# A change to a kernel

A Trainium2 kernel in raw Bass. Each change is traced through the code before it is run; then its result is given, and at the end why.

## The inputs

From the reference program:

~~~python
D_MODEL = 1024
BATCH = 1
SEQ = 512
DEPTH = 1
DEC_BATCH = 8
DEC_SEQ = 1
PAST_LEN = 4096
PAGE_SIZE = 128
W_SCONV = D_MODEL
K_SCONV = 3
W_CCONV = D_MODEL
K_CCONV = 31
D_IN_ALL = 3 * W_SCONV + 2 * W_CCONV + 2 * D_MODEL
N_EXPERTS = 64
TOP_K = 8
N_GROUPS = 8
TOPK_GROUPS = 4
D_EXPERT = D_MODEL // 4
D_SHARED = D_EXPERT
ROUTED_SCALE = 2.5
RMS_EPS = 1e-6
LN_EPS = 1e-5
kernel_name = "hybrid_gconv_conformer_moe_step"
_drawn_inputs = setup_inputs
def setup_inputs(seed: int = 0) -> dict:
    key = jax.random.key(seed)
    ks = list(jax.random.split(key, 40))
    nrm = lambda k, shape, s: jax.random.normal(k, shape, jnp.float32) * s
    L, D, E, F = DEPTH, D_MODEL, N_EXPERTS, D_EXPERT
    return {
        'x_prompt': nrm(ks[0], (BATCH, SEQ, D), 1.0),
        'x_sample': nrm(ks[1], (DEC_BATCH, DEC_SEQ, D), 1.0),
        'state_sconv': nrm(ks[2], (L, DEC_BATCH, K_SCONV - 1, W_SCONV), 1.0),
        'state_cconv': nrm(ks[3], (L, DEC_BATCH, K_CCONV - 1, W_CCONV), 0.5),
        'c_prompt': nrm(ks[4], (BATCH, D), 1.0),
        'c_sample': nrm(ks[5], (DEC_BATCH, D), 1.0),
        'w_ada': nrm(ks[6], (L, D, 6 * D), 0.5 * D ** -0.5),
        'b_ada': nrm(ks[7], (L, 6 * D), 0.02),
        'g_pre1': 1.0 + nrm(ks[8], (L, D), 0.02),
        'g_post1': 1.0 + nrm(ks[9], (L, D), 0.02),
        'g_pre2': 1.0 + nrm(ks[10], (L, D), 0.02),
        'g_post2': 1.0 + nrm(ks[11], (L, D), 0.02),
        'w_in': nrm(ks[12], (L, D, D_IN_ALL), D ** -0.5),
        'w_sconv': nrm(ks[13], (L, K_SCONV, W_SCONV), K_SCONV ** -0.5),
        'w_out_a': nrm(ks[14], (L, W_SCONV, D), W_SCONV ** -0.5),
        'w_cconv': nrm(ks[15], (L, K_CCONV, W_CCONV), K_CCONV ** -0.5),
        'b_cconv': nrm(ks[16], (L, W_CCONV), 0.02),
        'ln_g': 1.0 + nrm(ks[17], (L, W_CCONV), 0.02),
        'ln_b': nrm(ks[18], (L, W_CCONV), 0.02),
        'w_out_b': nrm(ks[19], (L, W_CCONV, D), W_CCONV ** -0.5),
        'b_out_b': nrm(ks[20], (L, D), 0.02),
        'w_o': nrm(ks[21], (L, D, D), D ** -0.5),
        'w_router': nrm(ks[22], (L, D, E), D ** -0.5),
        'e_bias': nrm(ks[23], (L, E), 0.01),
        'w1': nrm(ks[24], (L, E, D, F), D ** -0.5),
        'w3': nrm(ks[25], (L, E, D, F), D ** -0.5),
        'w2': nrm(ks[26], (L, E, F, D), F ** -0.5),
        'ws1': nrm(ks[27], (L, D, D_SHARED), D ** -0.5),
        'ws3': nrm(ks[28], (L, D, D_SHARED), D ** -0.5),
        'ws2': nrm(ks[29], (L, D_SHARED, D), D_SHARED ** -0.5),
    }
def setup_inputs(seed=0):
    import zlib
    import numpy as np
    out = dict(_drawn_inputs(seed))
    spreads = {}
    factors = {'g_post1': 3.122, 'g_post2': 8.0, 'ln_g': 5.758}
    for name, (base, spread) in spreads.items():
        noise = np.random.default_rng([zlib.crc32(name.encode()), seed]).standard_normal(out[name].shape)
        drawn = base * np.exp(spread * noise) if base else spread * noise
        out[name] = __import__('jax').numpy.asarray(drawn.astype(out[name].dtype))
    for name, factor in factors.items():
        out[name] = (out[name] * factor).astype(out[name].dtype)
    return out
~~~

## The kernel

This version passes the check below. Parts that the changes do not touch are left out, as marked.

~~~python
from contextlib import ExitStack
import concourse.bass as bass
from concourse import mybir
F32 = mybir.dt.float32
F32R = mybir.dt.float32r
F16 = mybir.dt.float16
I32 = mybir.dt.int32
U32 = mybir.dt.uint32
ALU = mybir.AluOpType
ACT = mybir.ActivationFunctionType
AX = mybir.AxisListType
ds = bass.ds
P = 128
# ... lines 14 to 23 left out
):
    D = x_prompt.shape[2]
    NP = x_prompt.shape[1]
# ... lines 27 to 29 left out
    C = D // P
    KS, KC = w_sconv.shape[1], w_cconv.shape[1]
    E, FE = w1.shape[1], w1.shape[3]
    TT = (T + P - 1) // P
    LAST = T - (TT - 1) * P
    TOPK, NG, TOPG = 8, 8, 4
    EG = E // NG
    NSEQ = NS + 1
    STRIP = P // 2
    STRIPS = (T * TOPK + E * (STRIP - 1)) // STRIP
    STEPS = (STRIPS + 3) // 4 * 2
    JOBS = STEPS + 2
    FT = FE // P
# ... lines 43 to 47 left out
    with ctx:
# ... lines 49 to 86 left out
        xT, hT, cv, va, mT = (region(n) for n in range(5))
# ... lines 88 to 107 left out
        RE = TT * E
# ... lines 109 to 112 left out
        eq, eqm = (xflat[:, o + n * TOPK * E:o + (n + 1) * TOPK * E].rearrange("p (k e) -> p k e", k=TOPK) for n in range(2))
# ... lines 114 to 118 left out
        sel, selm, repl = (xflat[:, o + n * RE:o + (n + 1) * RE].rearrange("p (i e) -> p i e", i=TT) for n in range(3))
# ... lines 120 to 133 left out
        ident = sb("ident", [P, P])
# ... lines 135 to 142 left out
        eactT = parts(("eactT", 256, F32))[0][:, :].rearrange("p (f s) -> p f s", f=2)
        vecs = sb("vecs", [P, NV])
        ada = sb("ada", [P, 6, C, NSEQ])
        sb("act_split_end", [P, 1024 - NV - 6 * C * NSEQ])
        ada4 = ada[:, :, :, :].rearrange("p a c s -> p (a c s)")[:, 2 * C * NSEQ:].rearrange("p (j n) -> p j n", j=C)
        stB = act5[:, 4 * R + 2 * D:4 * R + 2 * D + C * NS * (KC - 1)].rearrange("p (c n) -> p c n", c=C)
        assert 2 * D + C * NS * (KC - 1) <= R
        wide_n = [KC - 1 + NP, NS * KC, KS - 1 + NP, NS * KS, NS * KC]
# ... lines 151 to 160 left out
        rs = sb("rs", [P, T])
        tail = sb("tail", [P, C, 48])
        sflat = scr[:, :, :].rearrange("p n t -> p (n t)")
        one_of = act5[:, 2 * R + TT * D:2 * R + (2 * TT + 1) * D]
# ... lines 165 to 171 stand in the diff
        fold2 = tail[:, :, :].rearrange("p c n -> p (c n)")[:, 256:256 + E]
        w13 = [w6[:, a:a + 4096].rearrange("p (m n) -> p m n", m=2) for a in slot_at]
        w2raw = [w6[:, a + 4096:a + 6144].rearrange("p (k n) -> p k n", k=FT) for a in slot_at]
        ws13 = ring[:, 0, 0:4096].rearrange("p (m n) -> p m n", m=2)
        tailrows = rflat[0:48, ROWS0:ROWS0 + D]
        s1 = sb("s1", [P, C, NSEQ])
        smp = sb("smp", [P, C, NS])
        ebias = sb("ebias", [P, E])
        iot = sb("iot", [P, P])
        tokp1 = sb("tokp1", [P, TT])
# ... lines 182 to 185 left out
        mask16 = sb("mask16", [P, TT, E], F16)
        def s8(n):
            return sm[:, n, :].rearrange("p (i k) -> p i k", k=8)
        gates = sb("gates", [P, TT, TOPK])
        idxT = sb("idxT", [P, JOBS], I32)
        rowT = sb("rowT", [P, JOBS], I32)
        table = sb("table", [1, 5, E], I32)
        first_at, steps_of, used_by, half_of, few = (table[:, n, :] for n in range(5))
# ... lines 194 to 196 left out
        ps = ctx.enter_context(nc.psum_tensor("ps", [P, 8, 512], F32))
# ... lines 198 to 208 left out
        dve_step = sem("dve_step")
        pool_step = sem("pool_step")
        names = ("w_hi w_lo ada_row arow_done ada_T h_dve va_hi_act va_lo_pool h_lo_dve cv_lo_dve m_lo_dve sg_done ain_done acs_done abs_done glu_done ada2_done u_done v_done va_done "
                 "pa_chain pool_chain "
                 "vecs_pe vecs_act cT_pe cT_act xT_pe xT_act xs_pe xs_act xsq_act xstat_pe xrt_act stB_pe stB_act csilu_act "
                 "s1_dve xn_dve h_act h_s_dve tails_pe tailrows_act p2_dve g2_pe G2_act "
# ... lines 215 to 221 stand in the diff
        S = {n: sem(n) for n in names}
        rows_out = [sem(f"rows_out{b}") for b in range(2)]
        xg_in = sem("xg_in")
        y_out = [sem(f"y_out{b}") for b in range(2)]
# ... lines 226 to 229 left out
        def flat(ap):
            return ap.rearrange("p c t -> p (c t)")
# ... lines 232 to 234 left out
        def _(sp):
# ... lines 236 to 241 left out
            def passed():
                sp.sem_inc(S["passed"], 1)
            with sp.Fori(0, C // 2) as it:
                def ada_chunk(s):
                    chunk = sp.snap(it * 1024 + (s * 512 + 2 * D), min_val=2 * D, max_val=6 * D - 512)
# ... lines 247 to 250 left out
                for jj in range(2):
                    j = it * 2 + jj
                    for i, a in enumerate((4, 3, 0, 2, 1, 5, 6)):
# ... lines 254 to 256 left out
                        passed()
# ... lines 258 to 278 left out
                sp.dma_start(w2raw[slot],
                             w2[0, ds(e, 1), :, :].rearrange("a (k p) n -> p (a k) n", p=P)).then_inc(w2_in[slot], 16)
            for e in range(3):
# ... lines 282 to 287 stand in the diff
            sp.wait_ge(rows_out[0], 16 * 3)
            sp.wait_ge(rows_out[1], 16 * 2)
            up_weights(4, 5)
            down_weights(4, 5)
            sp.wait_ge(S["sh_mm"], 2 * FT)
# ... lines 293 to 295 left out
            def refill(e, before, u):
                slot = (u + 1) % DEEP
                steps = sp.value_load(used_by[0:1, ds(before, 1)], min_val=1, max_val=STEPS)
                sp.wait_ge(S["ex3"], steps)
                passed()
                up_weights(e, slot)
                sp.wait_ge(S["ex_y"], steps + 1)
                passed()
# ... lines 304 to 310 left out
            steps = sp.value_load(used_by[0:1, E - 4:E - 3], min_val=1, max_val=STEPS)
            sp.wait_ge(S["ex_y"], steps + 1)
            passed()
            sp.dma_start(x1back[:, 0:TT - 1, :], x1_dram[0:NP, :].rearrange("(i p) d -> p i d", p=P)).then_inc(spill, 16)
            sp.dma_start(x1back[0:LAST, TT - 1, :], x1_dram[NP:T, :]).then_inc(spill, 16)
            steps = sp.value_load(used_by[0:1, E - 3:E - 2], min_val=1, max_val=STEPS)
            sp.wait_ge(S["ex_y"], steps + 1)
# ... lines 318 to 348 left out
        def _(pool):
            n_step = [0]
            def link(ins):
                n_step[0] += 1
                ins.then_inc(pool_step, 1)
                pool.wait_ge(pool_step, n_step[0])
            for n in ("glu_done", "u_done", "va_done", "acs_done", "abs_done", "ain_done", "ada2_done", "v_done",
                      "m_done", "t_cp", "ex_yd", "ex_y"):
                pool.sem_inc(S[n], 1)
            pool.sem_inc(S["w_lo"], NU)
            pool.sem_inc(S["g_done"], 2)
            pool.sem_inc(S["m_chain"], 4)
            pool.sem_inc(S["yb_free"], 3)
# ... lines 362 to 389 left out
            pool.tensor_scalar(valid[:, :], tokp1[:, :], T + 0.5, None, ALU.is_lt).then_inc(consts, 1)
            pool.wait_ge(S["vecs_act"], 1)
            def split_lo(n, raw_slot, b):
                pool.wait_ge(S["w_hi"], n + 1)
                pool.tensor_tensor(wsplit[:, b, 1], raw[raw_slot], wsplit[:, b, 0], ALU.subtract).then_inc(S["w_lo"], 1)
# ... lines 395 to 398 left out
            def va_rest(c):
                pool.wait_ge(S["va_hi_act"], c + 1)
                pool.tensor_tensor(va_lo[:, c, :], va[:, c, :], va_hi[:, c, :], ALU.subtract).then_inc(S["va_lo_pool"], 1)
            split_lo(0, 0, 0)
            split_lo(1, 1, 1)
            with pool.Fori(0, C // 2) as it:
                for jj in range(2):
                    j = it * 2 + jj
                    for i in range(NU):
                        f = NU * jj + i
                        split_lo(it * 14 + (f + 2), (i + 2) % NU, f % 2)
                        if i == 3:
# ... lines 411 to 413 left out
                            pool.tensor_tensor(up[:, KS - 1:], acs[:, 0:NP], ain[:, 0:NP], ALU.mult).then_inc(S["pool_chain"], 1)
                            pool.tensor_tensor(us[:, :, KS - 1], acs[:, NP:T], ain[:, NP:T], ALU.mult).then_inc(S["pool_chain"], 1)
# ... lines 416 to 419 left out
                            pool.tensor_copy(tail[:, ds(j, 1), 38:40].rearrange("p a n -> p (a n)"), up[:, NP:NP + 2]).then_inc(S["pool_chain"], 1)
# ... lines 421 to 424 left out
                        if jj == 1 and i in (2, 3, 4, 6):
                            with pool.If(it > C // 2 - 2):
                                for c in {2: (0, 1), 3: (2, 3), 4: (4, 5), 6: (6, 7)}[i]:
                                    va_rest(c)
            for n in range(58, 80):
                split_lo(n, (n - 56) % 4, n % 2)
# ... lines 431 to 437 stand in the diff
            last_row, last_y = pool.alloc_register("last_row"), pool.alloc_register("last_y")
            pool.reg_mov(last_row, T - 1)
            pool.reg_mov(last_y, T * TOPK - 1)
            def wait_here():
                pool.sem_inc(S["passed"], 1)
            def gather(p, u):
                pool.tensor_copy(gidx[:, u:u + 1], idxT[:, ds(p, 1)]).then_inc(S["gcopy"], 1)
                pool.wait_ge(S["gcopy"], p + 1)
                wait_here()
                pool.indirect_dma_start(out=xg, out_offset=None, in_=h2_rows,
                                        in_offset=bass.IndirectOffsetOnAxis(ap=gidx[:, u:u + 1], axis=0),
                                        bounds_check=last_row, oob_is_err=False).then_inc(xg_in, 16)
            def scatter(p, u):
                pool.wait_ge(S["ex_yd"], p + 3)
                pool.tensor_copy(sidx[:, u:u + 1], rowT[:, ds(p, 1)]).then_inc(S["scopy"], 1)
                pool.wait_ge(S["scopy"], p + 1)
                wait_here()
                pool.indirect_dma_start(out=y_rows, out_offset=bass.IndirectOffsetOnAxis(ap=sidx[:, u:u + 1], axis=0),
                                        in_=yb[:, u, :], in_offset=None,
                                        bounds_check=last_y, oob_is_err=False).then_inc(y_out[u], 16)
            def rows_gone(u, gone):
                pool.wait_ge(y_out[u], gone)
                pool.sem_inc(S["yb_free"], 1)
            def step(it, u, gone, first=False):
                p = it * 2 + u
                pool.wait_ge(S["exT"], p * 2 + 2)
                gather(p + 1, 1 - u)
                if not first or it > 0:
                    scatter(p - 2, u)
                if not first or p > 2:
                    rows_gone(1 - u, gone + 16 * u)
            gather(0, 0)
            shared_gated(1)
            pool.wait_ge(S["table_dve"], 1)
            more = pool.value_load(few[0:1, 1:2], min_val=E // 4 - 2, max_val=STEPS // 2 - 2)
            for it in range(2):
                for u in range(2):
                    step(it, u, 0, True)
# ... lines 476 to 487 stand in the diff
            def mark(ins, name):
                ins.then_inc(S[name], 1)
            act.dma_start(c_tok[0:1, :], c_prompt).then_inc(crow_in, 16)
# ... lines 491 to 508 left out
            act.dma_start(ebias[:, :], e_bias.to_broadcast([P, E])).then_inc(late_in, 16)
            for c in range(C):
                act.wait_ge(S["xT_pe"], c + 1)
                mark(act.activation(xT[:, c, 0:NP], ps[:, c % 4, 0:NP], ACT.Copy), "xT_act")
# ... lines 513 to 530 left out
            def split_hi(raw_slot, b, loads):
                act.wait_ge(w_raw[raw_slot], loads)
                act.activation(wsplit[:, b, 0], raw[raw_slot], ACT.Copy).then_inc(S["w_hi"], 1)
# ... lines 534 to 545 left out
            def va_split(c):
                act.wait_ge(S["va_done"], c + 2)
                act.activation(va_hi[:, c, :], va[:, c, :], ACT.Copy).then_inc(S["va_hi_act"], 1)
# ... lines 549 to 552 left out
            def ada_rows(row, before):
                act.wait_ge(S["ada_row"], row)
                act.wait_ge(S["ada_T"], before)
                act.activation(arow[:, 0:512], ps[:, 4, :], ACT.Copy).then_inc(S["arow_done"], 1)
            with act.Fori(0, C // 2) as it:
                for jj in range(2):
                    j = it * 2 + jj
                    for i in range(NU):
                        f = NU * jj + i
                        bank = 2 * (f % 2)
# ... lines 563 to 601 left out
            def silu(j):
                act.wait_ge(S["ln_dve"], j + 1)
                for dst in (s_hi, cv):
                    ins = act.activation(dst[:, j, :], cv[:, j, :], ACT.Silu, bias=vecs[:, V_LB + j:V_LB + j + 1],
                                         scale=vecs[:, V_LG + j:V_LG + j + 1])
# ... lines 607 to 642 left out
            for j in range(C):
# ... lines 644 to 647 left out
                for h, (a, b) in enumerate(half):
                    ins = act.activation(tT[:, j, a:b], ps[:, q + h, 0:HT], ACT.Copy)
# ... lines 650 to 664 left out
            def x1_rows(i):
                n, b = (P if i < TT - 1 else LAST), (0, 2, 6, 0, 2)[i]
                act.wait_ge(S["x1t_T"], i + 1)
                act.activation(x1tok[0:n, i, :], ps[0:n, b:b + 2, :].rearrange("p b n -> p (b n)"), ACT.Copy).then_inc(S["x1t_done"], 1)
                act.wait_ge(S["x1t_done"], i + 1)
# ... lines 670 to 676 stand in the diff
            act.wait_ge(S["logits_pe"], 1)
            for h, (a, b) in enumerate(half):
                mark(act.activation(sg[:, a:b], ps[:, 4 + h, 0:HT], ACT.Copy), "lt_act")
            act.wait_ge(S["logits_pe"], 2)
# ... lines 681 to 683 left out
            preload(ACT.Silu)
            for i in range(3, TT):
                n = P if i < TT - 1 else LAST
                act.wait_ge(S["x1t_dve"], i - 2)
                act.dma_start(x1_dram[i * P:i * P + n, :], x1tok[0:n, i, :]).then_inc(spill, 16)
            def h2_rows_out(i):
# ... lines 690 to 693 left out
                act.activation(hx[0:n, i % 2, :], ps[0:n, 4:6, :].rearrange("p b n -> p (b n)"), ACT.Copy).then_inc(S["hx_done"], 1)
                act.wait_ge(S["hx_done"], i + 1)
                act.dma_start(h2_rows[i * P:i * P + n, :], hx[0:n, i % 2, :]).then_inc(rows_out[i % 2], 16)
            def shared_gate(f):
                act.wait_ge(S["sh_mm"], 2 * f + 1)
                if f == 1:
                    act.wait_ge(S["sh_act"], 1)
                for h, (a, b) in enumerate(half):
                    ins = act.activation(sg[:, a:b], ps[:, h, 0:HT], ACT.Silu)
                ins.then_inc(S["sh_ev"], 1)
            def shared_value(f):
                act.wait_ge(S["sh_mm"], 2 * f + 2)
                for h, (a, b) in enumerate(half):
                    ins = act.activation(rs[:, a:b], ps[:, 2 + h, 0:HT], ACT.Copy)
                ins.then_inc(S["sh_ev"], 1)
            h2_rows_out(0)
            h2_rows_out(1)
# ... lines 711 to 718 stand in the diff
                act.wait_ge(S["exT"], done)
                act.activation(flat(xe[:, 0:4, :]), ps[:, 0, :], ACT.Copy).then_inc(S["xe_act"], 1)
            def evict(p, u):
                act.wait_ge(S["ex_y"], p + 1)
                act.wait_ge(S["yb_free"], p + 1)
                act.activation(yb[:, 1 - u, :], ps[:, 4:6, :].rearrange("p b n -> p (b n)"), ACT.Copy).then_inc(S["ex_yd"], 1)
            first_rows(1)
# ... lines 726 to 741 stand in the diff
            mark(act.activation(G2, ps[:, 0:2, :].rearrange("p b n -> p (b n)"), ACT.Copy), "G2_act")
            mark(act.activation(G2s, ps[0:NS, 2:4, :].rearrange("p b n -> p (b n)"), ACT.Copy), "G2_act")
            def diagonals(n):
                if n >= 3:
                    act.wait_ge(S["stat_mm"], 3 * C + n - 1)
                for k in range(4):
                    ins = act.activation(diag[:, n % 2, k, :], ident[:, :], ACT.Copy, scale=gates[:, order[n], k:k + 1])
# ... lines 749 to 751 left out
            for n in range(TT):
# ... lines 753 to 759 left out
                act.activation(red[0:rows, 2:3], red[0:rows, 1:2], ACT.Sqrt, bias=eps[0:rows, 0:1], scale=1.0 / D).then_inc(S["fin_rt"], 1)
        @block.vector
        def _(dve):
            counts = {}
            def link(ins, name=None, wait=True):
                key = name or "dve_step"
                counts[key] = counts.get(key, 0) + 1
                ins.then_inc(S[name] if name else dve_step, 1)
                if wait:
                    dve.wait_ge(S[name] if name else dve_step, counts[key])
            tt, ts, stt = dve.tensor_tensor, dve.tensor_scalar, dve.scalar_tensor_tensor
            def bc(ap, n):
                return ap.unsqueeze(len(ap.shape)).to_broadcast(list(ap.shape) + [n])
            dve.wait_ge(S["xrt_act"], 2)
            link(dve.reciprocal(rs[:, :], rs[:, :]))
            for c in range(C):
                link(tt(hT[:, c, :], xT[:, c, :], rs[:, :], ALU.mult), "xn_dve", wait=False)
# ... lines 777 to 784 left out
            tt(h_hi[:, :, NP:T], smp[:, :, :], ada[:, 0, :, 1:NSEQ], ALU.add).then_inc(S["h_s_dve"], 1)
            tt(hT[:, :, NP:T], smp[:, :, :], ada[:, 0, :, 1:NSEQ], ALU.add).then_inc(S["h_s_dve"], 1)
            for c in range(C + 2):
                if c < C:
                    ts(hT[:, c, 0:NP], hT[:, c, 0:NP], s1[:, c, 0:1], ada[:, 0, c, 0:1], ALU.mult, ALU.add).then_inc(S["h_dve"], 1)
                if c == 2:
                    dve.wait_ge(S["h_s_dve"], 2)
                if c >= 2:
                    dve.wait_ge(S["h_act"], c - 1)
                    tt(h_lo[:, c - 2, :], hT[:, c - 2, :], h_hi[:, c - 2, :], ALU.subtract).then_inc(S["h_lo_dve"], 1)
# ... lines 795 to 797 left out
            with dve.Fori(0, C // 2) as it:
                for jj in range(2):
# ... lines 800 to 814 left out
                    tt(glus[:, :, KC - 1], ps[:, q + 1, NP - HT:HT], sg[:, NP:T], ALU.mult).then_inc(S["glu_done"], 1)
# ... lines 816 to 822 left out
                    for k in range(2, KC):
# ... lines 824 to 841 left out
                        elif k == 24:
                            dve.tensor_reduce(vv[:, NP:T], tmps[:, :, 0:KS], AX.X, ALU.add).then_inc(S["v_done"], 1)
# ... lines 844 to 854 left out
            tt(ada[:, 5], ada[:, 5], bc(vecs[:, V_POST2:V_POST2 + C], NSEQ), ALU.mult).then_inc(S["p2_dve"], 1)
# ... lines 856 to 860 left out
            def cv_rest(c):
                dve.wait_ge(S["s_act"], c + 1)
                tt(cv_lo[:, c, :], cv[:, c, :], s_hi[:, c, :], ALU.subtract).then_inc(S["cv_lo_dve"], 1)
# ... lines 864 to 871 left out
            for j in range(C):
                link(tt(cv[:, j, :], cv[:, j, :], rs[:, :], ALU.mult), "ln_dve", wait=False)
# ... lines 874 to 883 left out
            with dve.Fori(0, 2) as it:
                for jj in range(4):
# ... lines 886 to 896 left out
                    tt(m_lo[:, ds(j, 1), :].rearrange("p a t -> p (a t)"), mj, hj, ALU.subtract).then_inc(S["m_lo_dve"], 1)
            dve.wait_ge(S["tailrows_act"], 1)
            tt(fold2, ident[:, 0:E], ident[:, E:2 * E], ALU.add).then_inc(S["p2_dve"], 1)
            link(tt(ada[:, 2], ada[:, 2], bc(vecs[:, V_POST1:V_POST1 + C], NSEQ), ALU.mult))
            link(stt(out=s1[:, :, :], in0=ada[:, 4], scalar=1.0, in1=bc(vecs[:, V_PRE2:V_PRE2 + C], NSEQ),
# ... lines 902 to 904 left out
            link(tt(smp[:, :, :], tT[:, :, NP:T], ada[:, 2, :, 1:NSEQ], ALU.mult))
            link(tt(tT[:, :, NP:T], smp[:, :, :], rs[:, NP:T].unsqueeze(1).to_broadcast([P, C, NS]), ALU.mult))
            for c in range(C + 1):
                if c < C:
                    stt(out=tT[:, c, 0:NP], in0=tT[:, c, 0:NP], scalar=ada[:, 2, c, 0:1], in1=rs[:, 0:NP],
# ... lines 910 to 914 left out
            link(dve.reciprocal(rs[:, :], rs[:, :]))
            link(tt(smp[:, :, :], xT[:, :, NP:T], rs[:, NP:T].unsqueeze(1).to_broadcast([P, C, NS]), ALU.mult))
            link(tt(smp[:, :, :], smp[:, :, :], s1[:, :, 1:NSEQ], ALU.mult))
# ... lines 918 to 928 stand in the diff
            strip_i = e64[:, 5, :].bitcast(I32)
            first_strip = red[:, 0:1]
            link(dve.memset(one64, 1.0))
            dve.wait_ge(S["score_s_act"], 2)
            dve.wait_ge(late_in, 32)
            link(tt(sel, score, ebias[:, :].unsqueeze(1).to_broadcast([P, TT, E]), ALU.add))
            gs, g8, gi, gm, gneg, t8, wk8, wsum, wk9, val8 = (s8(n) for n in range(10))
# ... lines 936 to 938 left out
            top = eq
            for i in range(TT):
                for q in range(NG):
                    link(dve.max(out=top[:, q, 8 * i:8 * i + 8], in_=sel[:, i, q * EG:(q + 1) * EG]),
                         wait=(i == TT - 1 and q == NG - 1))
            tops = top[:, :, 0:8 * TT].rearrange("p q (i r) -> p i q r", r=8)
            link(tt(gs, tops[:, :, :, 0], tops[:, :, :, 1], ALU.add))
            for i in range(TT):
                link(dve.max(out=g8[:, i, :], in_=gs[:, i, :]), wait=(i == TT - 1))
            link(dve.memset(g8[:, :, TOPG:8], -2 * NEG))
            for i in range(TT):
                link(dve.match_replace(out=gm[:, i, :], in_to_replace=g8[:, i, :], in_values=gs[:, i, :], imm_value=2 * NEG),
                     wait=(i == TT - 1))
            link(ts(gneg, gm, 1.5 * NEG, NEG, ALU.is_gt, ALU.mult))
            link(tt(selm.rearrange("p i (g q) -> p (i g) q", g=NG), sel.rearrange("p i (g q) -> p (i g) q", g=NG),
                    bc(gneg.rearrange("p i g -> p (i g)"), EG), ALU.add))
            for i in range(TT):
                link(dve.max(out=t8[:, i, :], in_=selm[:, i, :]), wait=(i == TT - 1))
            for i in range(TT):
                link(dve.match_replace(out=repl[:, i, :], in_to_replace=t8[:, i, :], in_values=selm[:, i, :], imm_value=2 * NEG),
                     wait=(i == TT - 1))
            link(stt(out=mask16[:, :, :], in0=repl, scalar=1.5 * NEG, in1=bc(valid[:, :], E), op0=ALU.is_le, op1=ALU.mult), "mask_dve")
            def each(ap):
                return ap.unsqueeze(1).to_broadcast([P, TT, E])
# ... lines 963 to 965 left out
            link(ts(strip_i, cnt_ps, STRIP - 1.0, None, ALU.add))
            link(ts(strip_i, strip_i, 6, None, ALU.logical_shift_right))
            link(ts(strips, strip_i, 1.0, float(STRIP), ALU.max, ALU.mult))
            link(dve.tensor_tensor_scan(out=incl, data0=one64, data1=strips, initial=0.0, op0=ALU.mult, op1=ALU.add))
            link(stt(out=base1, in0=incl, scalar=1.0, in1=strips, op0=ALU.add, op1=ALU.subtract))
            link(tt(tmpr, rank_ps, each(base1), ALU.add))
            link(tt(place_of, tmpr, mask16[:, :, :], ALU.mult))
            for i in range(TT):
                link(dve.max(out=val8[:, i, :], in_=place_of[:, i, :]), wait=(i == TT - 1))
            link(ts(place, val8, -1.0, None, ALU.add))
            link(ts(row_i, place, P - 1, None, ALU.bitwise_and))
            link(dve.tensor_copy(g8, row_i))
# ... lines 978 to 1005 stand in the diff
            turn_of, beyond = strip_i[0:1, :], below[0:1, :]
            first = ps[0:1, 6, 3 * P:4 * P].rearrange("a (p two) -> a p two", two=2)[:, :, 0]
            link(ts(turn_of, first, 1.0, 43.0, ALU.add, ALU.mult))
            link(ts(turn_of, turn_of, 8, None, ALU.logical_shift_right))
            link(stt(out=beyond, in0=turn_of, scalar=-float(DEEP), in1=first, op0=ALU.mult, op1=ALU.add))
            link(ts(one64[0:1, :], beyond, RING - 1.5, 2.0 * R, ALU.is_gt, ALU.mult))
            link(ts(beyond, beyond, 1.0, float(SLOT), ALU.add, ALU.mult))
# ... lines 1013 to 1015 left out
            def token_tile(i, u):
                n = [(0, 3)[u]]
                eight = wsum[:, 1, :]
                def chain(ins, wait=True):
                    n[0] += 1
                    ins.then_inc(S["late_chain"], 1)
                    if wait:
# ... lines 1023 to 1025 left out
                def of_all(ap):
                    return at(ap).unsqueeze(1).to_broadcast([P, TOPK, E])
                if u > 0:
                    dve.wait_ge(S["late_chain"], i * LA + n[0])
                if u == 0:
                    chain(tt(eq, of_all(place_of), bc(at(val8), E), ALU.is_equal))
                    chain(tt(eqm, eq, of_all(score), ALU.mult))
                    chain(dve.tensor_reduce(eight, eqm, AX.X, ALU.add), wait=False)
                else:
                    chain(dve.tensor_reduce(wsum[:, 0, 0:1], eight, AX.X, ALU.add))
                    chain(dve.reciprocal(wsum[:, 0, 1:2], wsum[:, 0, 0:1]))
                    chain(tt(eight, eight, wsum[:, 0, 1:2].to_broadcast([P, TOPK]), ALU.mult))
                    chain(ts(at(gates), eight, ROUTED_SCALE, None, ALU.mult), wait=False)
            def second_rows(done):
                dve.wait_ge(S["exT"], done)
# ... lines 1041 to 1046 stand in the diff
                    with dve.If(it < TT):
                        tile = dve.snap(tile_no, min_val=0, max_val=TT - 1)
# ... lines 1049 to 1058 stand in the diff
                acc = accb[n % 2][0:rows, :]
                if n >= 2:
                    dve.wait_ge(rows_out[n % 2], 16 * (n // 2 + 3 - n % 2))
                if n == 0:
                    dve.wait_ge(smp_in, 48)
                    link(ts(acc, ysmp[0], gates[0:rows, i, 0:1], None, ALU.mult))
                    for k in range(1, TOPK):
                        link(stt(out=acc, in0=ysmp[k], scalar=gates[0:rows, i, k:k + 1], in1=acc, op0=ALU.mult, op1=ALU.add))
                else:
                    b, loads = 2 * ((n - 1) % 2) + 1, 16 * ((n - 1) // 2 + 1)
                    dve.wait_ge(yk_in[b][0], loads)
                    link(ts(acc, yk[b][:, 0, :], gates[:, i, 4:5], None, ALU.mult))
                    for k in range(5, TOPK):
                        if k == 6:
                            dve.wait_ge(yk_in[b][1], loads)
                        link(stt(out=acc, in0=yk[b][:, k - 4, :], scalar=gates[:, i, k:k + 1], in1=acc, op0=ALU.mult, op1=ALU.add))
# ... lines 1075 to 1085 left out
        def _(pe):
            def mark(ins, name):
                ins.then_inc(S[name], 1)
            mm, tr = pe.matmul, pe.transpose
# ... lines 1090 to 1233 left out
            for i in range(TT):
                n = P if i < TT - 1 else LAST
                b = (0, 2, 6, 0, 2)[i]
                if i >= 3:
                    pe.wait_ge(S["x1t_done"], i - 2)
                elif i == 2:
                    pe.wait_ge(S["lrt_act"], 4)
                for c in range(C):
                    ins = tr(ps[0:n, b + c // 4, (c % 4) * P:(c % 4 + 1) * P], xT[:, c, i * P:i * P + n], ident[:, :])
                ins.then_inc(S["x1t_T"], 1)
# ... lines 1244 to 1250 stand in the diff
            mark(ins, "logits_pe")
            pe.wait_ge(S["lt_act"], 2)
            pe.wait_ge(S["x1t_done"], 3)
            pe.wait_ge(S["p2_dve"], 2)
            for i in range(TT):
                n = P if i < TT - 1 else LAST
                ins = mm(ps[0:n, 6, i * E:(i + 1) * E], sg[:, i * P:i * P + n], fold2, start=True, stop=True)
            mark(ins, "logits_pe")
            def h2_T(i):
# ... lines 1260 to 1262 left out
                for c in range(C):
                    ins = tr(ps[0:n, 4 + c // 4, (c % 4) * P:(c % 4 + 1) * P], hT[:, c, i * P:i * P + n], ident[:, :])
                ins.then_inc(S["hx_T"], 1)
            def shared_up(f, m, h):
                w = ws13[:, m].rearrange("p (k n) -> p k n", k=C)[:, :, f * P:(f + 1) * P]
                a, b = half[h]
                for k in range(C):
                    ins = mm(ps[:, 2 * m + h, 0:HT], w[:, k, :], hT[:, k, a:b], start=(k == 0), stop=(k == C - 1))
                if h == 1:
                    ins.then_inc(S["sh_mm"], 1)
            h2_T(0)
            pe.wait_ge(w_late, 16 * C + 32)
            pe.wait_ge(S["x1t_done"], 3)
            pe.wait_ge(S["x1t_dve"], TT - 3)
# ... lines 1277 to 1280 left out
            for i in range(TT):
                for q in range(i):
                    mm(ps[:, 6, i * E:(i + 1) * E], ones16[:, :], mask16[:, q, :], start=(q == 0), stop=False)
                mm(ps[:, 6, i * E:(i + 1) * E], upper[:, :], mask16[:, i, :], start=(i == 0), stop=True)
            for i in range(TT):
                ins = mm(ps[:, 6, RE:RE + E], ones16[:, :], mask16[:, i, :], start=(i == 0), stop=(i == TT - 1))
# ... lines 1287 to 1291 left out
            h2_T(4)
            pe.wait_ge(S["sh_ev"], 1)
            shared_up(1, 0, 0)
# ... lines 1295 to 1300 stand in the diff
            ins.then_inc(S["idx_mm"], 1)
            pe.wait_ge(S["es_dve"], 1)
            mm(ps[0:1, 6, 3 * P:4 * P], red[:, 0:1], ident[:, :], start=True, stop=True).then_inc(S["es_pe"], 1)
            pe.wait_ge(S["sh_ev"], 2)
            shared_up(1, 1, 0)
            shared_up(1, 1, 1)
            pe.wait_ge(S["sh_ev"], 3)
            def rows_T(h):
                v = xg.rearrange("s (m c) -> s c m", c=C)
                for c in range(4 * h, 4 * h + 4):
                    ins = tr(ps[:, h, (c % 4) * P:(c % 4 + 1) * P], v[:, c, :], ident[:, :])
                return ins
            def up_product(bank, w):
                for k in range(C):
                    for a in range(2):
# ... lines 1316 to 1331 stand in the diff
            rows_T(1).then_inc(S["exT"], 1)
            pe.wait_ge(S["sh_ev"], 4)
            pe.wait_ge(S["table_dve"], 1)
            at_step = pe.alloc_register("step_pe")
            pe.reg_mov(at_step, 0)
            def expert(e, u, turn):
                slot = (u + 1) % DEEP
                steps = pe.value_load(steps_of[0:1, ds(e, 1)], min_val=0, max_val=STEPS)
                pe.wait_ge(w_big[slot], turn * 32 + (48 if slot < RING else 32))
                pe.wait_ge(w2_in[slot], turn * 16 + 16)
                with pe.If(steps > 0):
                    with pe.Fori(0, steps) as n:
                        p = pe.snap(at_step, min_val=0, max_val=STEPS - 1)
                        at_slot = pe.value_load(first_at[0:1, ds(p, 1)], min_val=0, max_val=slot_at[DEEP - 1])
                        up = [[t.rearrange("p (k n) -> p k n", k=C)
                               for t in (w6[:, ds(at_slot + m * 2048, 2048)], w13[slot][:, m])] for m in range(2)]
                        down = [w6[:, ds(at_slot + 4096, 2048)].rearrange("p (k n) -> p k n", k=FT), w2raw[slot]]
                        pe.wait_ge(S["xe_act"], p + 1)
                        pe.wait_ge(S["xe_dve"], p + 1)
                        up_product(2, up[0]).then_inc(S["ex1"], 1)
# ... lines 1352 to 1370 stand in the diff
                f = (4, 6, 0, 2, 4)[n]
                for h in range(2):
                    for k in range(FT):
# ... lines 1374 to 1384 stand in the diff
            for h in range(2):
                ins = mm(ps[0:NS, 2 + h, :], ident[0:NSEQ, 1:NSEQ], grow[:, h * 512:(h + 1) * 512], start=True, stop=True)
            mark(ins, "g2_pe")
# ... lines 1388 to 1390 left out
            for n in range(1, TT):
# ... lines 1392 to 1396 left out
                for k in range(4):
                    if k % 2 == 0:
                        pe.wait_ge(yk_in[b][k // 2], loads)
                    for h in range(2):
                        ins = mm(ps[:, f + h, :], diag[:, n % 2, k, :], yk[b][:, k, h * 512:(h + 1) * 512],
# ... lines 1402 to 1424 left out
~~~

## The check

Each version is built for the chip and then run in the instruction-level simulator with its race detector on. The run must end, and the outputs must be finite and agree with the reference within bounds. A version can fail by a data race, a semaphore race, a deadlock, NaN or inf, wrong values, a read of memory that it has not written, or a refusal by the build. The simulator fills memory that was never written with NaN and refuses most reads of bytes that still belong to an earlier tile.

## Change 1, to the kernel above

~~~diff
--- before.py
+++ after.py
@@ -165,7 +165,7 @@
         NA, NB = TOPK * P // 2, TOPK * JOBS
         oneA = one_of[:, 0:TT * NA].bitcast(F16).rearrange("p (i k n) -> p i k n", i=TT, k=TOPK)
         oneB = one_of[:, TT * NA:TT * (NA + NB)].bitcast(F16).rearrange("p (i k a n) -> p i k a n", i=TT, k=TOPK, a=2)
-        oneE = eqm.rearrange("p k e -> p (k e)")[:, 0:NB // 2].bitcast(F16).rearrange("p (k n) -> p k n", k=TOPK)
+        oneEs = [t.rearrange("p k e -> p (k e)")[:, 0:NB // 2].bitcast(F16).rearrange("p (k n) -> p k n", k=TOPK) for t in (eq, eqm)]
         assert TT * (NA + NB) <= TT * D + 160
         xg = sflat[:, 0:D]
         esil, eact = sg[:, 0:256], rs[:, 0:256]
@@ -215,7 +215,7 @@
                  "mean_pe cen_dve lrt_act ln_dve s_act x1_dve x1n_dve h2_act h2_s_dve logits_pe "
                  "lt_act score0_dve score_s_act mask_dve rank_pe idx_dve table_dve late_chain t_dve "
                  "g_done m_done m_chain t_cp stat_mm sqd idx_ab idx_mm hx_T hx_done "
-                 "x1t_T x1t_done x1t_dve sh_mm sh_ev sh_act "
+                 "x1t_T x1t_done x1t_dve h2_dve oneE_dve token_act turn_pool sh_mm sh_ev sh_act "
                  "exT xe_act xe_dve ex1 ex3 ex_sil ex_mul exA ea_act "
                  "ex_y ex_yd gcopy scopy passed yb_free es_dve es_pe y_there "
                  "diag_act yacc fin_sq fin_rt fin_out").split()
@@ -282,6 +282,7 @@
                 up_weights(e, e + 1)
                 down_weights(e, e + 1)
             sp.wait_ge(S["idx_mm"], 1)
+            sp.wait_ge(xg_in, 16)
             sp.wait_ge(spill, 16 * TT)
             up_weights(3, 4)
             down_weights(3, 4)
@@ -431,7 +432,15 @@
             def shared_gated(f):
                 pool.wait_ge(S["sh_ev"], 2 * f + 2)
                 pool.tensor_tensor(scr[:, 2 + f, :], sg[:, :], rs[:, :], ALU.mult).then_inc(S["sh_act"], 1)
+            def turn(i):
+                pool.wait_ge(S["oneE_dve"], i + 1)
+                pool.tensor_tensor(oneB[:, i, :, 1, :], oneEs[i % 2], iot[:, 0:TOPK].unsqueeze(2).to_broadcast([P, TOPK, JOBS]), ALU.mult
+                                   ).then_inc(S["turn_pool"], 1)
+            for i in range(3):
+                turn(i)
             shared_gated(0)
+            for i in range(3, TT):
+                turn(i)
             pool.wait_ge(rows_out[0], 16 * 3)
             pool.wait_ge(rows_out[1], 16 * 2)
             pool.wait_ge(S["idx_dve"], 1)
@@ -476,12 +485,26 @@
             with pool.Fori(0, more) as it:
                 for u in range(2):
                     step(it + 2, u, it * 16 + 16)
-            scatter(more * 2 + 2, 0)
-            rows_gone(1, more * 16 + 16)
-            scatter(more * 2 + 3, 1)
-            for b in range(2):
-                pool.wait_ge(y_out[b], more * 16 + 32)
+            odd = pool.value_load(few[0:1, 3:4], min_val=0, max_val=1)
+            with pool.If(odd > 0):
+                p = more * 2 + 4
+                pool.wait_ge(S["exT"], p * 2 + 2)
+                gather(p + 1, 1)
+                scatter(p - 2, 0)
+                rows_gone(1, more * 16 + 16)
+                scatter(p - 1, 1)
+                rows_gone(0, more * 16 + 32)
+                scatter(p, 0)
+                pool.wait_ge(y_out[0], more * 16 + 48)
                 wait_here()
+            with pool.If(odd < 1):
+                scatter(more * 2 + 2, 0)
+                rows_gone(1, more * 16 + 16)
+                scatter(more * 2 + 3, 1)
+                pool.wait_ge(y_out[0], more * 16 + 32)
+                wait_here()
+            pool.wait_ge(y_out[1], more * 16 + 32)
+            wait_here()
             pool.sem_inc(S["y_there"], 1)
         @block.scalar
         def _(act):
@@ -670,7 +693,7 @@
                 act.dma_start(x1_dram[i * P:i * P + n, :], x1tok[0:n, i, :]).then_inc(spill, 16)
             for i in range(3):
                 x1_rows(i)
-            for c in range(C):
+            for c in range(C - 2):
                 act.wait_ge(S["x1n_dve"], c + 1)
                 mark(act.activation(hT[:, c, 0:NP], hT[:, c, 0:NP], ACT.Identity, bias=ada[:, 3, c, 0:1],
                                     scale=s1[:, c, 0:1]), "h2_act")
@@ -711,8 +734,15 @@
             shared_gate(0)
             h2_rows_out(2)
             h2_rows_out(3)
+            def token(i):
+                act.wait_ge(S["oneE_dve"], i + 1)
+                act.activation(oneB[:, i, :, 0, :], oneEs[i % 2], ACT.Copy, scale=tokp1[:, i:i + 1]).then_inc(S["token_act"], 1)
+            token(0)
             shared_value(0)
+            token(1)
             h2_rows_out(4)
+            for i in range(2, TT):
+                token(i)
             shared_gate(1)
             shared_value(1)
             def first_rows(done):
@@ -726,16 +756,25 @@
             act.wait_ge(S["sh_act"], 2)
             act.wait_ge(S["table_dve"], 1)
             pairs = act.value_load(few[0:1, 0:1], min_val=E // 4, max_val=STEPS // 2)
+            odd = act.value_load(few[0:1, 3:4], min_val=0, max_val=1)
+            def one_pass(p, u):
+                evict(p, u)
+                act.wait_ge(S["ex1"], p + 1)
+                act.activation(esil, ps[:, 2, 0:256], ACT.Silu).then_inc(S["ex_sil"], 1)
+                for f in range(FT):
+                    act.wait_ge(S["exA"], p * 2 + (f + 1))
+                    act.activation(eactT[:, f, :], ps[:, 6 + f, 0:P], ACT.Copy).then_inc(S["ea_act"], 1)
+                first_rows(p * 2 + 3)
             with act.Fori(0, pairs) as it:
                 for u in range(2):
-                    p = it * 2 + u
-                    evict(p, u)
-                    act.wait_ge(S["ex1"], p + 1)
-                    act.activation(esil, ps[:, 2, 0:256], ACT.Silu).then_inc(S["ex_sil"], 1)
-                    act.wait_ge(S["exA"], p + 1)
-                    act.activation(flat(eactT), ps[:, 6, 0:256], ACT.Copy).then_inc(S["ea_act"], 1)
-                    first_rows(p * 2 + 3)
-            evict(pairs * 2, 0)
+                    one_pass(it * 2 + u, u)
+            with act.If(odd > 0):
+                one_pass(pairs * 2, 0)
+                evict(pairs * 2 + 1, 1)
+                act.sem_inc(S["passed"], 1)
+            with act.If(odd < 1):
+                evict(pairs * 2, 0)
+                act.sem_inc(S["passed"], 1)
             preload(ACT.Sqrt)
             act.wait_ge(S["late_chain"], LA * TT)
             act.wait_ge(S["g2_pe"], 1)
@@ -918,11 +957,13 @@
             link(tt(hT[:, :, NP:T], smp[:, :, :], ada[:, 3, :, 1:NSEQ], ALU.add), "h2_s_dve")
             for c in range(C):
                 link(tt(hT[:, c, 0:NP], xT[:, c, 0:NP], rs[:, 0:NP], ALU.mult), "x1n_dve", wait=False)
+            dve.wait_ge(S["x1n_dve"], C)
+            for c in range(C - 2, C):
+                ts(hT[:, c, 0:NP], hT[:, c, 0:NP], s1[:, c, 0:1], ada[:, 3, c, 0:1], ALU.mult, ALU.add).then_inc(S["h2_dve"], 1)
             for i in range(3, TT):
                 n, b = (P if i < TT - 1 else LAST), (0, 2, 6, 0, 2)[i]
                 dve.wait_ge(S["x1t_T"], i + 1)
                 dve.tensor_copy(x1tok[0:n, i, :], ps[0:n, b:b + 2, :].rearrange("p b n -> p (b n)")).then_inc(S["x1t_dve"], 1)
-            dve.wait_ge(S["x1n_dve"], C)
             dve.wait_ge(S["x1t_T"], TT)
             link(dve.memset(score[:, TT - 1, :], 0.5), "score0_dve")
             strips, incl, base1, one64, below = (e64[:, n, :] for n in range(5))
@@ -978,28 +1019,30 @@
             link(ts(row_i, place, 7, None, ALU.logical_shift_right))
             link(dve.tensor_copy(gi, row_i))
             for i in range(TT):
-                link(tt(oneE, iot[:, 0:JOBS].unsqueeze(1).to_broadcast([P, TOPK, JOBS]), bc(gi[:, i, :], JOBS), ALU.is_equal))
-                ts(oneB[:, i, :, 0, :], oneE, tokp1[:, i:i + 1], None, ALU.mult)
-                link(tt(oneB[:, i, :, 1, :], oneE, bc(iot[:, 0:TOPK], JOBS), ALU.mult), wait=False)
+                if i >= 2:
+                    dve.wait_ge(S["token_act"], i - 1)
+                    dve.wait_ge(S["turn_pool"], i - 1)
+                tt(oneEs[i % 2], iot[:, 0:JOBS].unsqueeze(1).to_broadcast([P, TOPK, JOBS]), bc(gi[:, i, :], JOBS), ALU.is_equal).then_inc(S["oneE_dve"], 1)
                 tt(oneA[:, i], iot[:, :].unsqueeze(1).to_broadcast([P, TOPK, P]), bc(g8[:, i, :], P), ALU.is_equal).then_inc(S["idx_ab"], 1)
-                dve.wait_ge(dve_step, counts["dve_step"])
             link(ts(below, incl, 1.0 / STRIP, slotid[:, 0:1], ALU.mult, ALU.is_le))
             link(dve.tensor_reduce(first_strip, below, AX.X, ALU.add))
             link(ts(first_strip, first_strip, E - 1.0, None, ALU.min), "es_dve")
             dve.wait_ge(S["idx_mm"], 1)
             link(ts(idxT[:, :], ps[:, 7, 0:JOBS], -1.0, None, ALU.add), "idx_dve")
-            unused = eq.rearrange("p k e -> p (k e)")[:, 0:JOBS]
+            unused = sel.rearrange("p i e -> p (i e)")[:, 0:JOBS]
             link(ts(unused, ps[:, 7, 0:JOBS], 0.5, 1e6, ALU.is_lt, ALU.mult), wait=False)
             link(ts(half_of, incl[0:1, :], 1.0 / STRIP, None, ALU.mult), wait=False)
             link(ts(used_by, incl[0:1, :], 1.0 / STRIP, 1.0, ALU.mult, ALU.add), wait=False)
-            link(ts(few, incl[0:1, E - 1:E].to_broadcast([1, E]), 1.0 / STRIP, 3.0, ALU.mult, ALU.add))
+            link(ts(few, incl[0:1, E - 1:E].to_broadcast([1, E]), 1.0 / STRIP, 1.0, ALU.mult, ALU.add))
             link(ts(half_of, half_of, 1, None, ALU.logical_shift_right), wait=False)
             link(ts(used_by, used_by, 1, None, ALU.logical_shift_right), wait=False)
-            link(ts(few, few, 2, None, ALU.logical_shift_right))
+            link(ts(few, few, 1, None, ALU.logical_shift_right))
+            link(ts(few[:, 0:2], few[:, 0:2], 1, None, ALU.logical_shift_right))
+            link(ts(few[:, 3:4], few[:, 3:4], 1, None, ALU.bitwise_and), wait=False)
             link(ts(few[:, 1:2], few[:, 1:2], -2.0, None, ALU.add), wait=False)
             link(dve.tensor_copy(steps_of[:, 0:1], half_of[:, 0:1]), wait=False)
             link(tt(steps_of[:, 1:E - 1], half_of[:, 1:E - 1], half_of[:, 0:E - 2], ALU.subtract), wait=False)
-            link(stt(out=steps_of[:, E - 1:E], in0=few[:, 0:1], scalar=2.0, in1=half_of[:, E - 2:E - 1], op0=ALU.mult, op1=ALU.subtract), wait=False)
+            link(tt(steps_of[:, E - 1:E], few[:, 2:3], half_of[:, E - 2:E - 1], ALU.subtract), wait=False)
             link(stt(out=unused, in0=ps[:, 7, 0:JOBS], scalar=float(TOPK), in1=unused, op0=ALU.mult, op1=ALU.add))
             link(stt(out=rowT[:, :], in0=ps[:, 7, JOBS:2 * JOBS], scalar=-float(TOPK), in1=unused, op0=ALU.add, op1=ALU.add), wait=False)
             dve.wait_ge(S["es_pe"], 1)
@@ -1041,6 +1084,14 @@
                 dve.tensor_copy(flat(xe[:, 4:8, :]), ps[:, 1, :]).then_inc(S["xe_dve"], 1)
             second_rows(2)
             pairs = dve.value_load(few[0:1, 0:1], min_val=E // 4, max_val=STEPS // 2)
+            odd = dve.value_load(few[0:1, 3:4], min_val=0, max_val=1)
+            def one_pass(p):
+                dve.wait_ge(S["ex_sil"], p + 1)
+                dve.wait_ge(S["ex3"], p + 1)
+                for f in range(FT):
+                    cols = slice(f * P, (f + 1) * P)
+                    tt(eact[:, cols], esil[:, cols], ps[:, 3, cols], ALU.mult).then_inc(S["ex_mul"], 1)
+                second_rows(p * 2 + 4)
             with dve.Fori(0, pairs) as it:
                 for u in range(2):
                     p = it * 2 + u
@@ -1049,10 +1100,10 @@
                         token_tile(tile, u)
                         if u:
                             dve.reg_add(tile_no, tile_no, 1)
-                    dve.wait_ge(S["ex_sil"], p + 1)
-                    dve.wait_ge(S["ex3"], p + 1)
-                    tt(eact, esil, ps[:, 3, 0:256], ALU.mult).then_inc(S["ex_mul"], 1)
-                    second_rows(p * 2 + 4)
+                    one_pass(p)
+            with dve.If(odd > 0):
+                one_pass(pairs * 2)
+                dve.sem_inc(S["passed"], 1)
             for n in range(TT):
                 i = order[n]
                 rows = P if i < TT - 1 else LAST
@@ -1244,7 +1295,10 @@
             pe.wait_ge(S["h2_s_dve"], 1)
             pe.wait_ge(late_in, 32)
             for k in range(C):
-                pe.wait_ge(S["h2_act"], k + 1)
+                if k < C - 2:
+                    pe.wait_ge(S["h2_act"], k + 1)
+                else:
+                    pe.wait_ge(S["h2_dve"], k - (C - 3))
                 for h, (a, b) in enumerate(half):
                     at = k % 2 * E
                     ins = mm(ps[at:at + E, 4 + h, 0:HT], wr[:, k, :], hT[:, k, a:b], start=(k < 2), stop=(k >= C - 2))
@@ -1295,6 +1349,8 @@
             shared_up(1, 0, 1)
             for i in range(TT):
                 pe.wait_ge(S["idx_ab"], i + 1)
+                pe.wait_ge(S["token_act"], i + 1)
+                pe.wait_ge(S["turn_pool"], i + 1)
                 for k in range(TOPK):
                     ins = mm(ps[:, 7, 0:2 * JOBS], oneA[:, i, k, :], oneB[:, i, k, :, :].rearrange("p a n -> p (a n)"), start=(i == 0 and k == 0),
                              stop=(i == TT - 1 and k == TOPK - 1))
@@ -1316,16 +1372,13 @@
                         ins = mm(ps[a * STRIP:(a + 1) * STRIP, bank, 0:FE], xe[:, k, a * STRIP:(a + 1) * STRIP], w[a][:, k, :],
                                  start=(k == 0), stop=(k == C - 1))
                 return ins
-            def act_T(src, bank):
-                for f in range(FT):
-                    ins = tr(ps[:, bank, f * P:(f + 1) * P], src[:, f * P:(f + 1) * P], ident[:, :])
-                return ins
-            def down_products(w):
+            def act_T(f):
+                return tr(ps[:, 6 + f, 0:P], eact[:, f * P:(f + 1) * P], ident[:, :])
+            def down_products(w, k):
                 for h in range(2):
-                    for k in range(FT):
-                        for a in range(2):
-                            ins = mm(ps[a * STRIP:(a + 1) * STRIP, 4 + h, :], eactT[:, k, a * STRIP:(a + 1) * STRIP],
-                                     w[a][:, k, h * 512:(h + 1) * 512], start=(k == 0), stop=(k == FT - 1))
+                    for a in range(2):
+                        ins = mm(ps[a * STRIP:(a + 1) * STRIP, 4 + h, :], eactT[:, k, a * STRIP:(a + 1) * STRIP],
+                                 w[a][:, k, h * 512:(h + 1) * 512], start=(k == 0), stop=(k == FT - 1))
                 return ins
             pe.wait_ge(xg_in, 16)
             rows_T(0).then_inc(S["exT"], 1)
@@ -1352,19 +1405,22 @@
                         up_product(3, up[1]).then_inc(S["ex3"], 1)
                         pe.wait_ge(xg_in, p * 16 + 32)
                         rows_T(0).then_inc(S["exT"], 1)
-                        pe.wait_ge(S["ex_mul"], p + 1)
-                        act_T(eact, 6).then_inc(S["exA"], 1)
+                        for f in range(FT):
+                            pe.wait_ge(S["ex_mul"], p * 2 + (f + 1))
+                            act_T(f).then_inc(S["exA"], 1)
                         rows_T(1).then_inc(S["exT"], 1)
-                        pe.wait_ge(S["ea_act"], p + 1)
                         pe.wait_ge(S["ex_yd"], p + 2)
-                        down_products(down).then_inc(S["ex_y"], 1)
+                        pe.wait_ge(S["ea_act"], p * 2 + 1)
+                        down_products(down, 0)
+                        pe.wait_ge(S["ea_act"], p * 2 + 2)
+                        down_products(down, 1).then_inc(S["ex_y"], 1)
                         pe.reg_add(at_step, at_step, 1)
             with pe.Fori(0, E // DEEP) as g:
                 for u in range(DEEP):
                     expert(g * DEEP + u, u, g)
             for u in range(E % DEEP):
                 expert(E // DEEP * DEEP + u, u, E // DEEP)
-            pairs = pe.value_load(few[0:1, 0:1], min_val=E // 4, max_val=STEPS // 2)
+            passes = pe.value_load(few[0:1, 2:3], min_val=E // 2, max_val=STEPS)
             def shared_down(n):
                 i = order[n]
                 rows = P if i < TT - 1 else LAST
@@ -1374,11 +1430,11 @@
                         ins = mm(ps[0:rows, f + h, :], scr[:, 2 + k, i * P:i * P + rows], ws2_back[:, k, h * 512:(h + 1) * 512],
                                  start=(k == 0), stop=(n == 0 and k == FT - 1))
                 return ins
-            pe.wait_ge(S["xe_act"], pairs * 2 + 1)
-            pe.wait_ge(S["xe_dve"], pairs * 2 + 1)
+            pe.wait_ge(S["xe_act"], passes + 1)
+            pe.wait_ge(S["xe_dve"], passes + 1)
             pe.wait_ge(w_late, 16 * C + 48)
             shared_down(1)
-            pe.wait_ge(S["ex_yd"], pairs * 2 + 2)
+            pe.wait_ge(S["ex_yd"], passes + 2)
             mark(shared_down(0), "stat_mm")
             for h in range(2):
                 mm(ps[:, h, :], firstrow[:, :], grow[:, h * 512:(h + 1) * 512], start=True, stop=True)
~~~

### Trace

1. The diff in order:
- `oneE` in `eqm` becomes `oneEs` over `eq` and `eqm`, with new semaphores.
- sp waits `xg_in` 16 before slot 4.
- Pool makes the turn half of `oneB`; ACT makes the token half.
- Pool, ACT and DVE each get an `odd` tail. PE uses `passes`.
- ACT's h2 loop stops at C-2; DVE does chunks 6 and 7 (`h2_dve`).
- `unused` moves from `eq` to `sel`; `few` and `steps_of[E-1]` are recomputed.
- `ex_mul`, `exA` and `ea_act` count two per pass. The transposes use banks 6 and 7, and the down product is split by k.

2. Sizes. T=520, TT=5, STRIPS=8192//64=128, STEPS=64, JOBS=66, NB=528. Each `oneEs` takes 264 of the 512 words of `eq` or `eqm`, and bitcasts to 8x66 F16. Token numbers up to 640 are exact in F16. Shapes agree: `iot[:, 0:TOPK].unsqueeze(2)` broadcasts to [P,8,66]. Pool touches SBUF only. ACT's Copy with a [P,1] `scale` is the form `diagonals` uses.

3. Does a writer overtake readers of `oneEs`? DVE trips 0 and 1 write `eq` and `eqm`. Trip 2 waits `token_act` 1 and `turn_pool` 1, which are the readers of trip 0. Trip 4 waits for 3, the readers of trip 2. PE waits `idx_ab`, `token_act` and `turn_pool` at i+1 before reading `oneA` and `oneB`. `token_tile` rewrites `eq` only after DVE waited `idx_mm`, which lies behind all five of both counts. The earlier use of `eq` as `top` ends in a linked add. Closed.

4. Do the new waits form a cycle? ACT runs gate(0), rows 2 and 3, token 0, value(0), token 1, rows 4, tokens 2 to 4. Pool runs turns 0 to 2, `shared_gated(0)` at `sh_ev` 2, then turns 3 and 4. DVE trip 2 needs only token 0 and turn 0. Trip 4 needs token 2 and turn 2, neither behind trip 4. PE reaches its index loop after `h2_T(4)` and `sh_ev` 1, which gate(0) gives. Rows 4 needs `h2_T(4)`, which is before the loop. gate(1) waits `sh_act` 1, and Pool gets there after value(0). No cycle on the printed lines.

5. Can sp hang at `xg_in` 16? The first gather needs `idx_dve`, `rows_out` 48 and 32, and Pool's turns. None follows a load after that sp point: `idx_mm` was already awaited there and comes after the shared products that needed `w_late`. Gather 1 waits `exT` 2, which is behind PE's own `xg_in` 16, so only one gather can supply the first 16.

6. h2. DVE waits `x1n_dve` 8, then updates chunks 6 and 7, giving `h2_dve` 1 and 2. PE waits k-5, so 1 at k=6 and 2 at k=7. ACT covers 0 to 5. Later PE readers of `hT` follow these waits in order. The `score` memset still follows `x1n_dve` 8 and `x1t_T` 5.

7. `few`. With n strips (65 to 128), `few` = n+1, then shifted once. Column 2 = (n+1)>>1 = passes (33 to 64). Columns 0 and 1 are shifted again: passes>>1, from 16 to 32. Column 3 is passes&1. Each in-place chain step is linked with a wait before its reader. n=65 gives passes 33, pairs 16, odd 1. The last expert gets passes - floor(incl[E-2]/128), so the total is passes. Bounds E//4=16, E//2=32 and 64 hold.

8. Odd tail, m = `more`, passes = 2m+5.
- Gathers run 0 to 2m+5, passes+1 of them. PE's last wait is (passes-1)*16+32 = 16(passes+1). Met.
- `yb_free` is 3+1+2m before the tail and 2m+6 after its two `rows_gone`. The last `evict(2m+5)` needs 2m+6. Met.
- `rows_gone(1, 16m+16)`: m+1 odd scatters done, freeing `yb` 1 for `evict(2m+4)`. `rows_gone(0, 16m+32)`: scatter 2m+2 done, freeing `yb` 0 and `sidx` 0.
- `scatter(2m+4)` waits `ex_yd` 2m+7 = passes+2, the total from 1 plus passes+1 evictions.
- Final `y_out` counts are m+3 and m+2 scatters: 16m+48 and 16m+32.

9. Even tail, passes = 2m+4: `yb_free` ends at 2m+5 and `evict(2m+4)` needs 2m+5. `y_out` gives 16m+32 twice. `scopy` stays sequential in both branches. The largest column, p+1, is at most 65, inside 66.

10. Could circular waiting arise in the odd tail? `scatter(2m+2)` needs `ex_yd` 2m+5, from `evict(2m+3)`, which needs `yb_free` 2m+4, already present. `scatter(2m+3)` needs `evict(2m+4)`, freed by the `rows_gone(1)` just before it. `scatter(2m+4)` needs `evict(2m+5)`, freed by `rows_gone(0)`. Each grant precedes its wait.

11. Inner pass. `ex_mul` p*2+1 and p*2+2 gate transposes into banks 6 and 7. ACT reads bank 6 while PE may write bank 7. The Trainium skill's PSUM page makes collisions a matter of the same bank and quadrant, so these are apart. Pass p+1's `act_T(0)` follows `ea_act` p*2+2. DVE overwrites `eact` only after the next `ex3`, later in PE order than both transposes. The skill's TensorE page has matmuls complete in program order. `esil` is rewritten after `exA` p*2+2, behind both multiplications. `eactT` is rewritten after the next `exA`, behind the down products.

12. Bank 7 held the index product. Its DVE readers precede the table, and PE waits `table_dve` before any pass. The exact increment line is left out, but the `rowT` read comes before the `es_pe` wait from which `first_at` is derived.

13. Down product. k=0 starts four groups: bank 4 halves 0-63 and 64-127, bank 5 the same; k=1 adds to each. The halves cover different quadrants, so no `start` clears another open group by the skill's zero region. `ex_yd` p+2 is awaited before the first write.

14. `unused` in `sel`: sel's last printed reads are linked. The offsets `o` are left out, so whether another live tensor lies on its first 66 columns cannot be read. The slots beyond `RING` carry an offset 2R, away from the first region if xflat is xT's.

15. Ends. PE waits `xe_act` and `xe_dve` passes+1, then `ex_yd` passes+2; both match totals 1+passes and 2+passes. `shared_down(1)` uses banks 6 and 7 after all `ea_act`.

16. No count, bank or buffer fails. The riskiest new access is the final scatter of an odd run from `yb` 0, closed by `ex_yd` p+3 and `rows_gone(0, more * 16 + 32)`. Remaining doubt sits in the unseen aliases of `sel`. The forecast is a pass.

Verdict before the run: it passes the check (chance of passing: 82 in 100).

### Result

The version passed the check. It also gave the right result on a Trainium2 chip.

## Why change 1 passed

A near version deadlocked:

~~~text
DeadlockException: Deadlock detected!
simulate(): machine quiescent with 15 timeline(s) still parked — deadlock:
  The program has branches, so an instruction said to be still to come may never run.
  Core 0: PE is stuck at I-8306 (Matmult, kernel.py:1366): xg_in (Sem240) is 784 and must be >= 800. Everything found on this core that adds to it has run; PL I-1060 (DMACopy, kernel.py:456) is the last in program order.
  Core 0: DVE is stuck at I-3524 (TensorCopy, kernel.py:1083): exT (Sem215) is 98 and must be >= 100. PE I-8309 (Matmult, kernel.py:1366) adds 1 on each pass of its loop, and PE is stuck in that loop at I-8306; 1 more instruction would add to it.
[cut]
~~~

From that version to this one:

~~~diff
--- before.py
+++ after.py
@@ -490,4 +490,5 @@
                 p = more * 2 + 4
                 pool.wait_ge(S["exT"], p * 2 + 2)
+                gather(p + 1, 1)
                 scatter(p - 2, 0)
                 rows_gone(1, more * 16 + 16)
@@ -1029,5 +1030,5 @@
             dve.wait_ge(S["idx_mm"], 1)
             link(ts(idxT[:, :], ps[:, 7, 0:JOBS], -1.0, None, ALU.add), "idx_dve")
-            unused = repl[:, 0, 0:JOBS] if JOBS <= E else sel.rearrange("p i e -> p (i e)")[:, 0:JOBS]
+            unused = sel.rearrange("p i e -> p (i e)")[:, 0:JOBS]
             link(ts(unused, ps[:, 7, 0:JOBS], 0.5, 1e6, ALU.is_lt, ALU.mult), wait=False)
             link(ts(half_of, incl[0:1, :], 1.0 / STRIP, None, ALU.mult), wait=False)
~~~

The easiest place to break is the odd tail. There PE still waits for one more gather than there are passes: pass p waits `xg_in` at `p * 16 + 32`. Pool supplies `gather(0, 0)`, four gathers in the first steps and 2·`more` in the loop. With an odd number of passes, 2·`more` + 5, that makes exactly one per pass, and `gather(p + 1, 1)` in the `odd > 0` branch adds the missing one.

The near version lacks that line. Its message shows `xg_in` at 784, which is 49 gathers, against 800. 800 = 48·16 + 32 is pass 48, the last of 49, so `more` is 22 and 1 + 4 + 44 = 49. DVE waits for `exT` 100 and sees 98: two initial increments plus two for each of 48 passes. Pool itself was not held there, because its wait `p * 2 + 2` asks for 98.

With the line the count is 50·16 = 800. The rule, that every wait needs enough increments on the path taken, comes from the code and the message. The other differing line is inert: `JOBS` is 66 and `E` is 64, so the near version also chose `sel`.

The trace in hindsight. Step 8 decided it: it counted passes + 1 gathers against PE's last wait, 16(passes + 1), and met the exact sum that the near version misses. Steps 9 and 10 closed the even branch and the order of grants and waits; their counts hold on recounting.



Step 16 named the last scatter as the riskiest access, while the near run broke at the last gather; step 8 had already covered that. Step 14 rested on left-out offsets and a guess about what `xflat` covers, and step 12 on the left-out `table_dve` increment. The pass, in the simulator and on the chip, showed no fault from either for the run inputs. The 49 passes belong to the near version's run; that this version's run also took the odd branch is likely.

To carry over. When a loop in pairs gains a separate tail for an odd pass, count every semaphore per branch, including the look-ahead gather that the consumer awaits in its last pass, and compare the totals with that consumer's last wait.
